# A change to a kernel

A Trainium2 kernel in raw Bass. Each change is traced through the code before it is run; then its result is given, and at the end why.

## The inputs

From the reference program:

~~~python
D_MODEL = 1024
BATCH = 1
SEQ = 256
DEPTH = 2
N_MIXERS = 2
N_HEADS = 8
HEAD_DIM = D_MODEL // N_HEADS
ATTN_WIDTH = N_HEADS * HEAD_DIM
BLOCK = 256
TOPK_BLOCKS = 3
QUERY_CHUNK = 32
CONV_WIDTH = 3
D_FF = int(math.ceil((8 * D_MODEL / 3) / 256) * 256)
N_ATTN_LAYERS = (DEPTH + 1) // 2
N_CONV_LAYERS = DEPTH // 2
EPS = 1e-6
N_A_LAYERS = DEPTH // 2
N_B_LAYERS = DEPTH - N_A_LAYERS
MIX_W = D_MODEL
MEM_LEN = 256
MEM_HEADS = 4
MEM_HEAD_DIM = 64
MEM_W = MEM_HEADS * MEM_HEAD_DIM
SEQ_MIX_W = MIX_W - MEM_W
HGRN_EXPAND = 128
HGRN_HEADS = SEQ_MIX_W // HGRN_EXPAND
HGRN_DK = HGRN_EXPAND
HGRN_DV = SEQ_MIX_W // HGRN_HEADS
HGRN_CHUNK = 64
SB_HEAD_DIM = 64
SB_HEADS = SEQ_MIX_W // SB_HEAD_DIM
SB_BLOCK = 128
A_IN_W = 4 * SEQ_MIX_W + MEM_W
B_IN_W = SEQ_MIX_W + MEM_W
N_GROUPS = 4
EXPERTS_PER_GROUP = 4
N_EXPERTS = N_GROUPS * EXPERTS_PER_GROUP
TOP_K_IN_GROUP = 2
D_EXPERT = 256
DEEPNORM_ALPHA = (2 * DEPTH) ** 0.25
DEEPNORM_BETA = (8 * DEPTH) ** -0.25
def setup_inputs(seed=0):
    out = dict(first_inputs(seed))
    for name, value in second_inputs(seed + 1).items():
        if name != "x":
            out[name + "_2"] = value
    return out
def setup_inputs(seed=0):
    import zlib
    import numpy as np
    out = dict(_drawn_inputs(seed))
    spreads = {}
    factors = {'norm_mix': 3.464,
     'norm_ffn': 4.515,
     'q_gain': 8.0,
     'k_gain': 8.0,
     'mem_2': 3.461,
     'a_gnorm_2': 8.0,
     'w_mem_kv_2': 2.999,
     'b_group_2': 8.0,
     'b_router_2': 8.0}
    for name, (base, spread) in spreads.items():
        noise = np.random.default_rng([zlib.crc32(name.encode()), seed]).standard_normal(out[name].shape)
        drawn = base * np.exp(spread * noise) if base else spread * noise
        out[name] = __import__('jax').numpy.asarray(drawn.astype(out[name].dtype))
    for name, factor in factors.items():
        out[name] = (out[name] * factor).astype(out[name].dtype)
    return out
~~~

## The kernel

This version passes the check below. Parts that the changes do not touch are left out, as marked.

~~~python
import math
from contextlib import ExitStack, contextmanager
import concourse.bass as bass
from concourse import mybir
F32 = mybir.dt.float32
F32R = mybir.dt.float32r
U8 = mybir.dt.uint8
I32 = mybir.dt.int32
ALU = mybir.AluOpType
ACT = mybir.ActivationFunctionType
AX = mybir.AxisListType
P = 128
S = 256
TT = S // P
D = 1024
KT = D // P
NC = 512
UK = 4
# ... lines 19 to 26 left out
GRP = 4
OVER = GRP - 1
NTILE = NEXP + OVER
# ... lines 30 to 38 left out
        self.sem, self.n, self.per, self.it = sem, 0, 0, None
    def value(self, ahead=0):
        return self.n + ahead if self.it is None else self.it * self.per + (self.n + ahead)
    def up(self, by=1):
        self.n += by
        return self.value()
# ... lines 45 to 73 left out
def build(nc, A, out):
    ctx = ExitStack()
    with ctx:
        def sb(name, shape, dt=F32):
            return ctx.enter_context(nc.sbuf_tensor(name, shape, dt))
        def sem(name):
            return ctx.enter_context(nc.semaphore(name))
# ... lines 81 to 86 left out
        FT = sb("features", [P, 20, S])
# ... lines 88 to 93 left out
        W = sb("scratch", [P, 41 * 256])
# ... lines 95 to 97 left out
        Z = sb("small", [P, 8 * 256])
        ah = sb("act_high", [P, 2, S], F32R)
        al = sb("act_low", [P, 2, S], F32R)
        ident = sb("ident", [P, P])
        ones = sb("ones", [P, P])
# ... lines 103 to 106 left out
        scol = sb("silu_c", [P, 8])
# ... lines 108 to 117 left out
        cring = W[:, 0:16 * 256].rearrange("p (s k n) -> p s k n", s=2, k=UK)
        accw = W[:, 16 * 256:32 * 256].rearrange("p (c n) -> p c n", n=NC)
        gb = W[:, 32 * 256:40 * 256].rearrange("p (g n) -> p g n", g=2)
        pfx = W[:, 0:6 * 256].rearrange("p (h t) -> p h t", h=HG)
        sfx = W[:, 6 * 256:12 * 256].rearrange("p (h t) -> p h t", h=HG)
        qd = W[:, 12 * 256:18 * 256].rearrange("p (h t) -> p h t", h=HG)
        kd = W[:, 18 * 256:24 * 256].rearrange("p (h t) -> p h t", h=HG)
        scD = W[:, 24 * 256:30 * 256].rearrange("p (h t) -> p h t", h=HG)
        scX = W[:, 30 * 256:33 * 256].rearrange("p (h t) -> p h t", h=HG)
        nstrict = W[:, 24 * 256:24 * 256 + 384]
        nones = W[:, 26 * 256:26 * 256 + P]
        mk = W[:, 33 * 256:37 * 256].rearrange("p (l b m) -> p l b m", l=2, b=2)
        mv = W[:, 37 * 256:41 * 256].rearrange("p (l t n) -> p l t n", l=2, t=2)
        lnv = W[:, 0:8 * 256].rearrange("p (g n) -> p g n", g=2)
        mstrict = W[:, 8 * 256:8 * 256 + 384]
        rw = W[:, 10 * 256:10 * 256 + 160].rearrange("p (k n) -> p k n", k=KT)
        rbias = W[:, 11 * 256:11 * 256 + 20]
        rt = W[:, 12 * 256:20 * 256]
# ... lines 136 to 144 left out
        rw_both = rt[:, 512:832].rearrange("p (k n) -> p k n", k=KT)
        rw_gained, rw_shifted = rw_both[:, :, 0:20], rw_both[:, :, 20:40]
        chosen_by = rt[:, 408:448].rearrange("p (t c) -> p t c", t=TT)
        uses, group_hot = chosen_by[:, :, 0:NEXP], chosen_by[:, :, NEXP:NEXP + GRP]
        least = rt[:, 2004:2020]
        in_windows = FT[:, :, :].rearrange("p (w a) t -> p w (a t)", a=4).rearrange("p w (k s) -> p w k s", s=P)
        ps = ctx.enter_context(nc.psum_tensor("ps", [P, 8, 512], F32))
        raw_loaded = [sem(f"raw_loaded{i}") for i in range(RAW)]
        cols_loaded = sem("cols_loaded")
# ... lines 154 to 160 stand in the diff
        mem_turned = sem("mem_turned")
        mem_high = sem("mem_high")
        mem_low = sem("mem_low")
        mem_stored = sem("mem_stored")
        mem_back = sem("mem_back")
        h_split = sem("h_split")
        l_split = sem("l_split")
        unit_used = sem("unit_used")
        act_step = sem("act_step")
        dve_step = sem("dve_step")
# ... lines 171 to 176 stand in the diff
        stat_ready = sem("stat_ready")
        x0_ready = sem("x0_ready")
        row0_ready = sem("row0_ready")
        xn_ready = sem("xn_ready")
        xt_ready = sem("xt_ready")
        v_ready = sem("v_ready")
# ... lines 183 to 249 left out
        scores_cleared = sem("scores_cleared")
        late_taken = sem("late_taken")
        row1_ready = sem("row1_ready")
        x0_summed = sem("x0_summed")
        x1_summed = sem("x1_summed")
# ... lines 255 to 266 stand in the diff
        def mod(which):
            return modA[:, 8 * which:8 * which + 8], modB[:, 8 * which:8 * which + 8]
        def shifted_parts(g):
            return Z[:, 512 * g:512 * g + 512].rearrange("p (k t) -> p k t", k=2)
        def ln_cols(kind, layer):
            o = C_LN + 32 * kind + 8 * layer
# ... lines 273 to 275 left out
        spare = FT[:, 16:20, :].rearrange("p k t -> p (k t)")
        def moba_wave(w):
            heads = []
            for h in (2 * w, 2 * w + 1):
                q, k, v = FT[:, h, :], FT[:, 8 + h, :], tv[:, :, h * P:(h + 1) * P]
                heads.append(dict(
                    scores=((0, P, q[:, 0:P], k[:, 0:P]), (P, 3 * P, q[:, P:S], k[:, 0:S])),
                    masked=(0, 2 * P), outs=((0, S, v[:, 0, :], 0), (P, S, v[:, 1, :], 2 * P))))
            return dict(heads=heads, w=3 * P, spans=((0, P), (P, 3 * P)), turns=((0, 0), (P, P), (2 * P, 2 * P)),
                        blk=2 * w, nb=2, rows=P, turned=[two_rows(x) for x in (W[:, 20 * 256:24 * 256], W[:, 16 * 256:20 * 256], spare, W[:, 20 * 256:24 * 256])],
                        prob=[two_rows(spare), tv[:, :, NC:2 * NC], two_rows(Z[:, 0:1024]), two_rows(Z[:, 1024:2048])][w])
        def mem_wave(l, w):
            heads = []
            for a in range(2):
                r = slice(64 * a, 64 * a + 64)
                q, k = FT[r, 18 + w, :], mk[r, l, w, :]
                v = mv[:, l, :, 128 * w + 64 * a:128 * w + 64 * a + 64]
                heads.append(dict(
                    scores=((0, S, q[:, 0:P], k), (S, 2 * S, q[:, P:S], k)), masked=(),
                    outs=((0, S, v[:, 0, :], 0), (0, S, v[:, 1, :], 2 * P))))
            places = [W[:, o * 256:o * 256 + 1024].rearrange("p (a c) -> p a c", a=2) for o in (16, 20)] if l else \
                [FT[:, 12:16, :].rearrange("p (a k) t -> p a (k t)", a=2), tv[:, :, 0:NC]]
            return dict(heads=heads, w=4 * P, spans=((0, S), (S, 2 * S)),
# ... lines 299 to 316 left out
        def sb_buf(w):
            x = FT[:, :, :].rearrange("p k t -> p (k t)")[:, 3072 + (w % 4) * 768:] if w % 4 < 2 else Z[:, (w % 4 - 2) * 1024:]
# ... lines 319 to 332 left out
        def block_decay(m):
# ... lines 334 to 336 left out
            return W[:, o:o + 1536 // m].rearrange("p (h b) -> p h b", h=HG)
# ... lines 338 to 344 left out
            return slice(3 * u, 3 * u + 3)
        def gather_bank(k):
            return ps[:, 4 + k // 2, (k % 2) * S:(k % 2 + 1) * S]
        def level_bank(l, u):
            return 4 + 2 * u
        @block.sync
# ... lines 351 to 371 stand in the diff
                u = n[0] + j
                slot = u % RAW
                if u >= RAW or hsp.it is not None:
                    sp.wait_ge(h_split, hsp.up())
                    sp.wait_ge(l_split, lsp.up())
                sp.dma_start(dst_a(raw[slot]), src_a).then_inc(raw_loaded[slot], 16)
                sp.dma_start(dst_b(raw[slot]), src_b).then_inc(raw_loaded[slot], 16)
# ... lines 379 to 384 left out
            def two_columns(wa, c0, wb, c1):
                va, vb = (w.rearrange("(k p) n -> p k n", p=P) for w in (wa, wb))
# ... lines 387 to 398 left out
            def ffn(chunks, gu, dn):
                gu(0, 0)
                n[0] += 2
                loops, rest = divmod(chunks - 1, 2)
                with looped(sp, loops, {hsp: 6, lsp: 6}) as it:
# ... lines 404 to 417 left out
            def moe(layer):
# ... lines 419 to 438 left out
                sp.wait_ge(over_ready, layer + 1)
# ... lines 440 to 451 left out
            for c in (0, 2, 1, 3, 4, 5):
                columns(A["w_qkv"][0], c * NC, NC)
                if c == 1:
                    for dst, src in ((ntri[:, :], A["k_ntri"]), (mcausal[:, :], A["k_causal"]),
                                     (levels_in, A["k_levels"])):
                        sp.dma_start(dst, src).then_inc(masks_loaded, 16)
# ... lines 458 to 468 left out
            sp.wait_ge(mem_low, 4)
            for kept, part in zip(mem_kept, (mem_h, mem_l)):
                sp.dma_start(kept, part[:, :, :].bitcast(F32)).then_inc(mem_stored, 16)
            for c0, c1 in ((4 * MIX, MIX), (MIX + FW, None), (0, None), (NC, 2 * MIX + NC), (2 * MIX, None), (3 * MIX, None)):
                if c1 is None:
                    columns(A["a_w_in_2"][0], c0, NC)
                else:
                    two_columns(A["a_w_in_2"][0], c0, A["a_w_in_2"][0], c1)
            columns(A["a_w_in_2"][0], 3 * MIX + NC, FW)
            for c in range(2):
                columns(A["w_o_2"][0], c * NC, NC)
            moe(0)
            columns(A["w_mem_kv_2"][1], 0, NC)
            w_kv, w_q = A["w_kv_shared_2"], A["b_w_in_2"][0]
            two_columns(w_q, MIX, w_kv, NC)
            columns(w_kv, 0, NC)
            columns(w_q, 0, NC)
            two_columns(w_q, NC, w_kv, MIX + NC)
            columns(w_kv, MIX, NC)
            for c in range(2):
                columns(A["w_o_2"][1], c * NC, NC)
# ... lines 490 to 492 left out
            for t in range(TT):
                sp.wait_ge(x_ready, xrd.up())
                sp.dma_start(out.rearrange("b (t p) d -> p (b t) d", p=P)[:, t, :], xs[:, t, :]).then_inc(out_done, 16)
            sp.wait_ge(out_done, 32)
        @block.gpsimd
        def _(pool):
            used = Count(ada_used)
            def ada(layer, c0, c1):
                v = A["w_ada"][layer].rearrange("(k p) n -> p k n", p=P)
                def chunk(c):
                    for q in range(2):
                        pool.wait_ge(ada_used, used.up())
                        pool.dma_start(cring[:, q, :, :], v[:, q * UK:(q + 1) * UK, bass.ds(c * NC, NC)]) \
# ... lines 506 to 511 stand in the diff
                    c0 = 5
                with looped(pool, c1 - c0, {used: 2}) as it:
                    chunk(it + c0)
            def gate_rows(layer):
                for g, c0 in enumerate((2 * D, 5 * D)):
                    pool.dma_start(gb[:, g, :], A["b_ada"][layer:layer + 1, c0:c0 + D].to_broadcast([P, D])) \
# ... lines 518 to 529 left out
            def ln_rows(kind, layer):
                pool.dma_start(lnv[:, 0, :], A[f"ln_{kind}_g_2"][layer:layer + 1, :].to_broadcast([P, D])) \
                    .then_inc(row_loaded, 16)
                pool.dma_start(lnv[:, 1, :], A[f"ln_{kind}_b_2"][layer:layer + 1, :].to_broadcast([P, D])) \
                    .then_inc(row_loaded, 16)
            def router_rows(layer):
# ... lines 536 to 539 left out
                pool.dma_start(rbias[:, 0:4], A["b_group_2"][layer:layer + 1, :].to_broadcast([P, 4])) \
                    .then_inc(row_loaded, 16)
                pool.dma_start(rbias[:, 4:20], A["b_router_2"][layer:layer + 1, :].to_broadcast([P, 16])) \
# ... lines 543 to 549 left out
            def apply_rows(turns):
                pool.wait_ge(x_ready, xrd.up())
                pool.wait_ge(xt_ready, 4 * turns - 4)
                first = {7: 1, 9: GRP + 1}
                pool.wait_ge(row_loaded, ROWS[turns])
                for t in range(TT):
                    if turns != 8:
                        pool.wait_ge(scattered, first[turns] + 2 * t)
# ... lines 558 to 563 left out
                    elif turns != 8:
                        pool.wait_ge(scattered, first[turns] + 1)
                    else:
                        pool.wait_ge(unit_used, PLAN["kv"] + 3 + 4 * t)
                    pool.tensor_tensor(xs[:, t, :], xs[:, t, :], lnv[:, 1, :], ALU.add).then_inc(ln_applied if t else pool_step, 1)
# ... lines 569 to 582 left out
        def _(act):
# ... lines 584 to 696 left out
                act.activation(xs[:, 1, :], xs[:, 1, :], ACT.Identity, bias=st[:, 7:8], scale=st[:, 5:6]).then_inc(x_ready, 1)
                act.wait_ge(x_ready, xrd.up())
            act.wait_ge(cols_loaded, 16)
            scr = Count(sc_ready)
            act.activation(scol[:, :], cols[:, C_C:C_C + 8], ACT.Exp, scale=-1.0).then_inc(sc_ready, 1)
            scr.up()
# ... lines 703 to 708 stand in the diff
            lin = [0]
            flip = [0]
            def pair(b=0, e=2):
                o = 2 * ((lin[0] + flip[0]) % 2)
                return ps[:, o + b:o + e, :]
# ... lines 714 to 717 left out
            sq, rs = Z[:, 0:1024], Z[:, 1024:2048]
# ... lines 719 to 755 left out
            def values_out(c):
                act.activation(tv[:, :, c * NC:(c + 1) * NC], pair(), ACT.Copy).then_inc(lin_evac, 1)
# ... lines 758 to 815 left out
            def ffn(ph, chunks, with_mem=False):
                def silu():
                    act.wait_ge(unit_used, used.up())
                    act.activation(Z[:, 0:512].rearrange("p (t n) -> p t n", t=2), ps[:, 0:2, 0:FW], ACT.Silu).then_inc(sil_ready, 1)
# ... lines 820 to 858 left out
            def gated_high(g):
                act.activation(hh[:, 4 * g:4 * g + 4, :], Z[:, 1024 * g:1024 * g + 1024].rearrange("p (k t) -> p k t", k=4), ACT.Copy).then_inc(hh_ready, 1)
# ... lines 861 to 897 left out
            def features(b0, nb, func, last=True, skip=0, scale=1.0):
                src = pair().rearrange("p a (b t) -> p (a b) t", t=S)[:, skip:skip + nb, :]
                act.activation(FT[:, b0:b0 + nb, :], src, func, scale=scale).then_inc(lin_evac if last else act_step, 1)
# ... lines 901 to 945 left out
            act.activation(FT[:, 6:12, :], sfx, ACT.Exp, bias=st[:, 64:65], scale=-1.0).then_inc(exp_ready, 1)
# ... lines 947 to 952 left out
            act.activation(W[:, 18 * 256:18 * 256 + 1512], W[:, 18 * 256:18 * 256 + 1512], ACT.Exp).then_inc(exp_ready, 1)
# ... lines 954 to 984 left out
            act.activation(hh[:, HG:HG + 2, :], FT[:, 18:20, :], ACT.Copy).then_inc(hh_ready, 1)
# ... lines 986 to 1029 left out
            def moe(ph, scale, shift):
# ... lines 1031 to 1057 left out
                def silu():
                    act.wait_ge(unit_used, used.up())
                    act.activation(Z[:, 0:FW], ps[:, 0, 0:FW], ACT.Silu).then_inc(sil_ready, 1)
# ... lines 1061 to 1187 left out
            for i in range(2, SBH // 2 + 3):
# ... lines 1189 to 1196 left out
                if i == 5:
                    act.activation(hh[:, HG:HG + 2, :], FT[:, 18:20, :], ACT.Copy).then_inc(hh_ready, 1)
# ... lines 1199 to 1209 left out
        def _(dve):
# ... lines 1211 to 1230 left out
            accd, usedd = Count(ada_acc), Count(ada_used)
# ... lines 1232 to 1260 left out
            dve.wait_ge(dve_step, step.up())
            dve.wait_ge(sc_ready, 1)
            dve.tensor_scalar(scol[:, :], scol[:, :], 1.0, None, ALU.add).then_inc(dve_step, 1)
            dve.wait_ge(dve_step, step.up())
            dve.reciprocal(scol[:, :], scol[:, :]).then_inc(dve_step, 1)
# ... lines 1266 to 1271 stand in the diff
                    dve.wait_ge(ada_loaded[q], 16 * (g - 3) if it is None else it * 32 + 16 * (g - 3))
                    for k in range(UK):
                        w, s = cring[:, q, k, :], scol[:, UK * q + k:UK * q + k + 1]
                        if q == k == 0:
                            i = dve.tensor_scalar(acc, w, s, None, ALU.mult)
                        else:
                            i = dve.scalar_tensor_tensor(acc, w, s, acc, ALU.mult, ALU.add)
                        i.then_inc(ada_used if k == UK - 1 else ada_acc, 1)
                        dve.wait_ge(ada_used if k == UK - 1 else ada_acc, (usedd if k == UK - 1 else accd).up())
            ft_acc = FT[:, :, :].rearrange("p (c a) t -> p c (a t)", a=2)
            def acc_of(layer, c):
                if layer == 0:
                    return ft_acc[:, c % 10, :] if c < 4 or c >= 10 else layer0_acc(c)
                return ft_acc[:, c + 2, :] if c < 8 else accw[:, c - 4, :]
            msum, mtk = Count(mod_sums), Count(mod_taken)
            def mod_cols(layer, which, bank):
                dve.wait_ge(mod_sums, msum.up())
# ... lines 1289 to 1292 left out
                dve.tensor_tensor(modB[:, o], m[:, 0:8], b[:, 0:8], ALU.add).then_inc(dve_step, 1)
                dve.wait_ge(dve_step, step.up())
                dve.tensor_tensor(modA[:, o], m[:, 8:16], b[:, 8:16], ALU.add).then_inc(dve_step, 1)
                dve.wait_ge(dve_step, step.up())
                dve.scalar_tensor_tensor(modA[:, o], modA[:, o], 1.0, gain, ALU.add, ALU.mult).then_inc(mod_taken, 1)
                dve.wait_ge(mod_taken, mtk.up())
            def mod_gate(g, bank):
                dve.wait_ge(mod_sums, msum.up())
                dve.tensor_tensor(gb[:, g, :], ps[:, bank:bank + 2, :].rearrange("p a b -> p (a b)"), gb[:, g, :], ALU.add).then_inc(mod_taken, 1)
# ... lines 1302 to 1327 left out
            def transposed_mod(scale, shift):
                for g in range(2):
                    dve.wait_ge(xt_ready, xt.up())
                    xt.up()
                    for q in range(2):
                        k = 2 * g + q
                        i = dve.tensor_scalar(Z[:, k * S:(k + 1) * S], ps[:, 4 + g, q * S:(q + 1) * S],
                                              scale[:, k:k + 1], shift[:, k:k + 1], ALU.mult, ALU.add)
# ... lines 1336 to 1340 left out
                    dve.tensor_tensor(hl[:, 2 * g:2 * g + 2, :], shifted_parts(g), hh[:, 2 * g:2 * g + 2, :].bitcast(F32),
                                      ALU.subtract).then_inc(h_ready, 1)
                    hr.up()
                for g in (2, 3):
                    low(g)
            def transposed_plain(bank=4):
# ... lines 1347 to 1368 stand in the diff
            ahead(0)
            rsr, nrm = Count(rs_ready), Count(normed)
            def qk_norm(c):
                dve.wait_ge(rs_ready, rsr.up())
                b = 4 * (0, 2, 1, 3)[c]
                f = FT[:, b:b + 4, :].rearrange("p k t -> p (k t)")
                gain = cols[:, C_KG:C_KG + 1] if c % 2 else st[:, 62:63]
                dve.scalar_tensor_tensor(f, f, gain, Z[:, 1024:2048], ALU.mult, ALU.mult).then_inc(normed, 1)
# ... lines 1377 to 1392 left out
            def probs(waves, w):
# ... lines 1394 to 1397 left out
                for t, (c0, c1) in enumerate(m["spans"]):
                    z = m["prob"][:, :, c0:c1]
                    r = st[:, 24 + 4 * b + t:28 + 4 * b:2].unsqueeze(2).to_broadcast([P, 2, c1 - c0])
# ... lines 1401 to 1452 left out
            def add_gated(g, after):
                for a in range(2):
                    for t in range(TT):
# ... lines 1456 to 1465 left out
                        dve.tensor_tensor(xs[:, t, c], xs[:, t, c], tv[:, t, c], ALU.add).then_inc(x_ready if last else x0_ready, 1)
# ... lines 1467 to 1478 left out
            def ffn(ph, chunks, weight, extra=None, first_extra=None, tail=None):
                def product(c, r=0):
                    dve.wait_ge(sil_ready, silr.up())
                    for t in range(TT):
                        sil = Z[:, t * FW:(t + 1) * FW]
                        up = ps[:, t, FW:2 * FW]
                        dve.scalar_tensor_tensor(
                            Z[:, 512 + t * FW:512 + (t + 1) * FW], sil, weight(t, c), up, ALU.mult, ALU.mult).then_inc(act_ready, 1)
# ... lines 1487 to 1544 left out
            for c in range(6):
# ... lines 1546 to 1557 left out
                if c in (2, 3):
                    f = cu[:, 4 * (c - 2):4 * (c - 1), :].rearrange("p k t -> p (k t)")
                    dve.tensor_tensor(f, f, Z[:, 1024 * (c % 2):1024 * (c % 2) + 1024], ALU.mult).then_inc(lin_taken, 1)
                    dve.wait_ge(lin_taken, ptk.up())
                    for k in range(4 * (c - 2), 4 * (c - 1)):
# ... lines 1563 to 1565 left out
                        dve.scalar_tensor_tensor(cy[:, k, 1:S], cu[:, k, 0:S - 1], w(1), cy[:, k, 1:S], ALU.mult, ALU.add).then_inc(dve_step, 1)
                        dve.wait_ge(dve_step, step.up())
                        dve.scalar_tensor_tensor(cy[:, k, 2:S], cu[:, k, 0:S - 2], w(0), cy[:, k, 2:S], ALU.mult, ALU.add).then_inc(dve_step, 1)
# ... lines 1569 to 1602 left out
            dve.scalar_tensor_tensor(sfx, f, 0.0, kd, ALU.max, ALU.add).then_inc(qk_in, 1)
            dve.wait_ge(qk_in, dkr.up())
            ahead(PLAN["a_in"] + 5)
            for m in (1, 2, 4, 8, 16, 32):
                pairs = block_decay(m).rearrange("p h (b c) -> p h b c", c=2)
                dve.tensor_tensor(block_decay(2 * m), pairs[:, :, :, 0], pairs[:, :, :, 1],
                                  ALU.add).then_inc(sums_ready if m == 32 else dve_step, 1)
# ... lines 1610 to 1632 left out
            for l in range(8):
                m = 2 ** max(l - 1, 0)
                for u in range(2):
                    hs = half_heads(u)
                    dve.wait_ge(lev_scores, levs.up())
                    if l:
                        qb, ka, nb = halves(qd[:, hs, :], m)[:, :, 1, :], halves(kk[:, hs, :], m)[:, :, 0, :], 3 * S // (2 * m)
                        dve.tensor_tensor(qb, qb, pair_decay(m, hs, 0).to_broadcast([P, nb, m]), ALU.mult).then_inc(dve_step, 1)
                        dve.wait_ge(dve_step, step.up())
                        dve.tensor_tensor(ka, ka, pair_decay(m, hs, 1).to_broadcast([P, nb, m]), ALU.mult).then_inc(dk_ready, 1)
# ... lines 1643 to 1649 left out
            dve.tensor_tensor(hl[:, HG:HG + 2, :], FT[:, 18:20, :], hh[:, HG:HG + 2, :].bitcast(F32), ALU.subtract).then_inc(ol_ready, 1)
# ... lines 1651 to 1677 left out
            def router_gain(layer):
# ... lines 1679 to 1684 left out
                if layer == 0:
                    dve.wait_ge(small_loaded, 32)
                    dve.scalar_tensor_tensor(slot_tri[:, :], ident[:, :], SLOT0, mstrict[:, 0:P], ALU.mult, ALU.add).then_inc(dve_step, 1)
                    step.up()
                    dve.tensor_tensor(join[:, :], ident[0:40, 0:20], ident[0:40, 20:40], ALU.add).then_inc(dve_step, 1)
# ... lines 1690 to 1694 left out
            def post_norm(after, last=False):
# ... lines 1696 to 1698 left out
                def quarter(t, a):
# ... lines 1700 to 1710 left out
                    dve.scalar_tensor_tensor(x, x, ALPHA, ps[:, 4 + 2 * t + a, :], ALU.mult, ALU.add).then_inc(done, 1)
                    dve.wait_ge(done, count.up())
                def quarter_stats(t, a):
                    o = 32 + 12 * t + 6 * a
                    dve.bn_stats(st[:, o:o + 6], xs[:, t, a * NC:(a + 1) * NC]).then_inc(dve_step, 1)
# ... lines 1716 to 1726 left out
                def router_terms():
                    base = rt[:, 928:948]
                    dve.wait_ge(router_shift, rsum.value(1))
                    dve.tensor_tensor(base, ps[:, 6, 20:40], rbias, ALU.add).then_inc(dve_step, 1)
# ... lines 1731 to 1754 left out
                if last:
                    dve.wait_ge(row_loaded, 368)
                    for t in range(TT):
# ... lines 1758 to 1763 left out
                        dve.scalar_tensor_tensor(x, x, st[:, 4 + t:5 + t], lnv[:, 1, :], ALU.mult, ALU.add).then_inc(x_ready, 1)
# ... lines 1765 to 1787 left out
            def sort_in():
# ... lines 1789 to 1791 left out
                for t in range(TT):
                    dve.scalar_tensor_tensor(lg[:, 20 * t:20 * t + 20], ps[:, 3, 20 * t:20 * t + 20], st[:, 4 + t:5 + t],
                                             rt[:, 960 + 20 * t:980 + 20 * t], ALU.mult, ALU.add).then_inc(dve_step, 1)
# ... lines 1795 to 1806 left out
                dve.tensor_tensor(g3(ex), g3(lg), mx.unsqueeze(2).to_broadcast([P, 10, 4]), ALU.subtract).then_inc(router_ready, 1)
# ... lines 1808 to 1818 left out
                dve.scalar_tensor_tensor(g3(negs), g3(sums[:, 2, 0:NEXP]), -4.0, group_ids[:, 24:28].unsqueeze(1).to_broadcast([P, GRP, 4]),
                                         ALU.mult, ALU.add).then_inc(dve_step, 1)
# ... lines 1821 to 1823 left out
                dve.tensor_tensor(g3(least), g3(negs), tops.unsqueeze(2).to_broadcast([P, GRP, 4]), ALU.is_equal).then_inc(dve_step, 1)
                done()
                dve.tensor_tensor(in_least, sums[:, :, 0:NEXP], least.unsqueeze(1).to_broadcast([P, 3, NEXP]), ALU.mult).then_inc(dve_step, 1)
                done()
                dve.tensor_reduce(of_least, in_least.rearrange("p r (g e) -> p r g e", e=4), AX.X, ALU.add).then_inc(dve_step, 1)
# ... lines 1829 to 1831 left out
                dve.tensor_tensor(others, others, of_least[:, TT:TT + 1, :].to_broadcast([P, TT, GRP]), ALU.add).then_inc(dve_step, 1)
# ... lines 1833 to 1835 left out
                def select(w0):
                    for t in range(TT):
                        dve.tensor_tensor(sel_r[t][:, w0 * P:(w0 + 2) * P].rearrange("p (w s) -> p w s", w=2),
                                          slots.unsqueeze(1).to_broadcast([P, 2, P]),
                                          place[:, t, w0:w0 + 2].unsqueeze(2).to_broadcast([P, 2, P]), ALU.is_equal).then_inc(sel_ready, 1)
# ... lines 1841 to 1848 left out
            def over_selection():
# ... lines 1850 to 1852 left out
                dve.tensor_scalar(over, over, -float(P), None, ALU.add).then_inc(dve_step, 1)
# ... lines 1854 to 1857 left out
            def over_start():
                many, base, last, at = rt[:, 352:356], rt[:, 360:361], rt[:, 361:362], rt[:, 468:484]
                behind, three, four = rt[:, 364:367], rt[:, 368:371], rt[:, 372:376]
                dve.tensor_reduce(many, g3(negs), AX.X, ALU.add).then_inc(dve_step, 1)
# ... lines 1862 to 1866 left out
                dve.tensor_tensor(g3(at), g3(at), many.unsqueeze(2).to_broadcast([P, GRP, 4]), ALU.mult).then_inc(dve_step, 1)
# ... lines 1868 to 1874 left out
                dve.tensor_scalar(three, group_ids[:, 28:28 + OVER], base, None, ALU.add).then_inc(dve_step, 1)
# ... lines 1876 to 1878 left out
                dve.tensor_tensor(three, three, behind, ALU.add).then_inc(dve_step, 1)
# ... lines 1880 to 1888 left out
                dve.tensor_tensor(gate, three, four[:, 0:3], ALU.add).then_inc(dve_step, 1)
# ... lines 1890 to 1893 left out
            def best_two():
# ... lines 1895 to 1899 left out
                dve.tensor_reduce(g3(beaten), pairs.rearrange("p g j i -> p g i j"), AX.X, ALU.add).then_inc(dve_step, 1)
                done()
                dve.tensor_reduce(g3(beats), pairs, AX.X, ALU.add).then_inc(dve_step, 1)
# ... lines 1903 to 1905 left out
                dve.tensor_tensor(g3(best), g3(beats), group_ids[:, 24:28].unsqueeze(1).to_broadcast([P, 10, 4]), ALU.is_gt).then_inc(dve_step, 1)
                done()
            def gates():
                sums = rt[:, 256:266]
                dve.wait_ge(exp_ready, exr.up())
                dve.tensor_reduce(sums, g3(ex), AX.X, ALU.add).then_inc(dve_step, 1)
# ... lines 1912 to 1914 left out
                dve.tensor_reduce(mx, g3(best), AX.X, ALU.add).then_inc(dve_step, 1)
# ... lines 1916 to 1921 left out
                dve.tensor_tensor(share, group_hot, by_tile(sums)[:, :, 0:1].to_broadcast([P, TT, GRP]), ALU.mult).then_inc(dve_step, 1)
# ... lines 1923 to 1925 left out
                for t in range(TT):
                    dve.tensor_tensor(g3(gate[:, t, :]), g3(best[:, 20 * t + 4:20 * t + 20]),
                                      share[:, t, :].unsqueeze(2).to_broadcast([P, 4, 4]), ALU.mult).then_inc(gates_ready if t else dve_step, 1)
                    dve.wait_ge(gates_ready if t else dve_step, (gtr if t else step).up())
            def gates_in():
# ... lines 1931 to 1933 left out
                dve.tensor_reduce(rt[:, 372:376], ps[:, 3, 128:128 + NEXP].rearrange("p (g e) -> p e g", e=4), AX.X, ALU.add).then_inc(dve_step, 1)
# ... lines 1935 to 2007 left out
            def sb_soft(w):
# ... lines 2009 to 2011 left out
                dve.scalar_tensor_tensor(nb, sb_scores(w), 0.0, nb, ALU.max, ALU.add).then_inc(dve_step, 1)
# ... lines 2013 to 2016 left out
            def sb_logs(w):
                dve.wait_ge(rest_ready, rr.up())
                dve.scalar_tensor_tensor(sb_buf(w), sb_scores(w), 0.0, nstrict.unsqueeze(1).to_broadcast([P, 2, 384]),
                                         ALU.min, ALU.add).then_inc(la_ready, 1)
# ... lines 2021 to 2033 left out
            for i in range(2, SBH // 2 + 3):
# ... lines 2035 to 2040 left out
                if i == 6:
                    dve.wait_ge(hh_ready, hhr.up())
                    dve.tensor_tensor(hl[:, HG:HG + 2, :], FT[:, 18:20, :], hh[:, HG:HG + 2, :].bitcast(F32), ALU.subtract).then_inc(ol_ready, 1)
# ... lines 2044 to 2049 left out
        def _(pe):
# ... lines 2051 to 2118 left out
            def turn_halves(fill):
                for t in range(TT):
                    pe.wait_ge(xn_ready, xn.up())
                    for g in (0, 2, 1, 3):
                        for k in range(2):
                            c = (2 * g + k) * P
                            i = pe.transpose(ps[:, 4 + g, k * S + t * P:k * S + (t + 1) * P], tv[:, t, c:c + P], ident[:, :])
# ... lines 2126 to 2128 left out
                    if t == 0:
                        keep_busy(fill, 0)
            usedd, msum, mtk = Count(ada_used), Count(mod_sums), Count(mod_taken)
            ft_acc = FT[:, :, :].rearrange("p (c a) t -> p c (a t)", a=2)
            def keep_busy(count, bank):
                for _ in range(count):
                    pe.matmul(ps[:, bank, 0:P], ones[:, :], ident[:, :], start=True, stop=True)
            def acc_of(layer, c):
                if layer == 0:
                    return ft_acc[:, c % 10, :] if c < 4 or c >= 10 else layer0_acc(c)
                return ft_acc[:, c + 2, :] if c < 8 else accw[:, c - 4, :]
            def mod_cols(layer, which, bank, cs=range(4)):
                for c in cs:
                    for q in range(4):
                        width = P if bank == 3 else 1
                        i = pe.matmul(ps[:, bank, 4 * c + q:4 * c + q + width], acc_of(layer, 6 * which + c)[:, q * P:(q + 1) * P],
                                      ones[:, 0:width], start=True, stop=True)
                if c == 3:
                    i.then_inc(mod_sums, 1)
                    msum.up()
            def mod_gate(layer, g, bank):
                for c in range(2):
# ... lines 2151 to 2183 stand in the diff
            sqs, rsr = Count(sq_sum), Count(rs_ready)
            def square_sums():
                for a in range(2):
                    i = pe.matmul(ps[:, 4 + a, :], ones[:, :], Z[:, a * 512:(a + 1) * 512], start=True, stop=True)
                i.then_inc(sq_sum, 1)
                sqs.up()
# ... lines 2190 to 2192 left out
            def scores(waves, banks, w):
                for a, m in enumerate(waves[w]["heads"]):
                    bank = score_banks(w, banks)[:, a, :]
                    for c0, c1, x, y in m["scores"]:
                        i = pe.matmul(bank[:, c0:c1], x, y, start=True, stop=not m["masked"], skip_group_check=True)
                        if m["masked"]:
                            i = pe.matmul(bank[:, c1 - P:c1], ident[:, :], mcausal[:, :], start=False, stop=True,
                                          skip_group_check=True)
                i.then_inc(s_ready, 1)
                sr.up()
            def mem_scores(l, evacuated):
                pe.wait_ge(lin_evac, evacuated)
                for w in range(2):
                    for a, m in enumerate(MEM[l][w]["heads"]):
                        for c0, c1, x, y in m["scores"]:
                            i = pe.matmul(ps[:, 4 + 2 * w + a, c0:c1], x, y, start=True, stop=True, skip_group_check=True)
# ... lines 2209 to 2211 left out
            def mem_turns(l, w):
                pe.wait_ge(p_ready, pr.up())
                for a in range(2):
                    for x, y in MEM[l][w]["turns"]:
                        i = pe.transpose(ps[:, 4 + 2 * w + a, y:y + P], MEM[l][w]["prob"][:, a, x:x + P], ident[:, :])
# ... lines 2217 to 2313 left out
            pe.wait_ge(ada_used, usedd.up(4))
# ... lines 2315 to 2329 left out
            pe.wait_ge(ada_used, usedd.up(8))
# ... lines 2331 to 2417 left out
            def ffn_gate(layer):
                pe.wait_ge(ada_used, usedd.up(4))
                mod_gate(layer, 1, 0)
            ffn("ffn0", NFF, before_last=lambda: ffn_gate(0))
            pe.wait_ge(ada_used, usedd.up(8))
# ... lines 2423 to 2426 left out
            for c in range(6):
                if c == 1:
                    pe.wait_ge(ada_used, usedd.up(4))
                    mod_gate(1, 0, 4)
                if c == 2:
                    pe.wait_ge(ada_used, usedd.up(4))
                elif c == 3:
                    pe.wait_ge(ada_used, usedd.up(4))
# ... lines 2435 to 2447 left out
            def mem_block(q, b, pair):
# ... lines 2449 to 2451 left out
                for k in range(UK):
                    m_h, m_l, w_h, w_l = mem_h[:, UK * q + k, :], mem_l[:, UK * q + k, :], wh[u][:, k, :], wl[u][:, k, :]
                    first, last = q == k == 0 and b % 2 == 0, q == 1 and k == UK - 1
# ... lines 2455 to 2590 left out
            def router():
# ... lines 2592 to 2603 left out
                for t in range(TT):
                    i = pe.matmul(ps[:, 3, 20 * t:20 * t + 20], router_out[:, t * P:(t + 1) * P], join[:, :], start=True, stop=True,
                                  skip_group_check=True)
# ... lines 2607 to 2612 left out
            def moe():
# ... lines 2614 to 2644 left out
                def other_windows():
                    pe.wait_ge(gather_taken, gtk.up(KT - 2))
# ... lines 2647 to 2667 left out
                def sel_turn():
                    pe.wait_ge(gather_taken, gtk.up(KT))
# ... lines 2670 to 2703 left out
                def down(c):
                    first, last = c % GRP == 0, c % GRP == GRP - 1 or c == NTILE - 1
# ... lines 2706 to 2784 left out
            def sb_outs(w):
# ... lines 2786 to 2788 left out
                for a in range(2):
# ... lines 2790 to 2792 left out
                    j = pe.matmul(o[:, P:S], tv[:, 1, 64 * h:64 * h + 64], nb[:, S:S + P], start=False, stop=True,
                                  skip_group_check=True)
# ... lines 2795 to 2862 left out
~~~

## The check

Each version is built for the chip and then run in the instruction-level simulator with its race detector on. The run must end, and the outputs must be finite and agree with the reference within bounds. A version can fail by a data race, a semaphore race, a deadlock, NaN or inf, wrong values, a read of memory that it has not written, or a refusal by the build. The simulator fills memory that was never written with NaN and refuses most reads of bytes that still belong to an earlier tile.

## Change 1, to the kernel above

~~~diff
--- before.py
+++ after.py
@@ -154,7 +154,7 @@
         small_loaded = sem("small_loaded")
         masks_loaded = sem("masks_loaded")
         x_loaded = sem("x_loaded")
-        ada_first = [sem(f"ada_first{i}") for i in range(6)]
+        ada_first = [sem(f"ada_first{i}") for i in range(KT)]
         ada_loaded = [sem(f"ada_loaded{i}") for i in range(2)]
         row_loaded = sem("row_loaded")
         mem_loaded = sem("mem_loaded")
@@ -171,6 +171,9 @@
         ada_used = sem("ada_used")
         ada_acc = sem("ada_acc")
         sc_ready = sem("sc_ready")
+        wide_ready = sem("wide_ready")
+        mod_rows_low = sem("mod_rows_low")
+        mod_rows_high = sem("mod_rows_high")
         mod_sums = sem("mod_sums")
         mod_taken = sem("mod_taken")
         root_ready = sem("root_ready")
@@ -255,12 +258,11 @@
         mem_kept = [nc.dram_tensor(f"mem_kept_{name}", [P, KT, S], F32, kind="Internal").ap() for name in ("high", "low")]
         block = ctx.enter_context(nc.Block())
         used_until = PLAN["end"]
-        first_halves = [cring[:, 0, :, :], cring[:, 1, :, :],
-                        W[:, 16 * 256:24 * 256].rearrange("p (k n) -> p k n", k=UK),
-                        W[:, 24 * 256:32 * 256].rearrange("p (k n) -> p k n", k=UK),
-                        Z[:, :].rearrange("p (k n) -> p k n", k=UK),
-                        FT[:, 8:16, :].rearrange("p (k a) t -> p k (a t)", k=UK),
-                        cring[:, 0, :, :], cring[:, 1, :, :]]
+        first_rows = [cring[:, 0, :, :].rearrange("p k n -> p (k n)"), cring[:, 1, :, :].rearrange("p k n -> p (k n)"),
+                      W[:, 16 * 256:24 * 256], W[:, 24 * 256:32 * 256], Z[:, :], FT[:, 8:16, :].rearrange("p k t -> p (k t)"),
+                      FT[:, 0:8, :].rearrange("p k t -> p (k t)"), cring[:, 1, :, :].rearrange("p k n -> p (k n)")]
+        silu_wide = W[:, 32 * 256:33 * 256].rearrange("p (k m) -> p k m", k=KT)
+        mod_rows = FT[:, 0:2, :].rearrange("p a t -> p (a t)")
         levels_in = FT[:, 16:20, :].rearrange("p a t -> p (a t)")
         def layer0_acc(c):
             return accw[:, c - 4 if c < 6 else c - 2, :]
@@ -351,21 +353,18 @@
         def _(sp):
             xr = A["x"].rearrange("b (t p) d -> p (b t) d", p=P)
             wa = A["w_ada"][0].rearrange("(k p) n -> p k n", p=P)
-            def first_ada(h):
-                c, q = divmod(h, 2)
-                sp.dma_start(first_halves[h], wa[:, q * UK:(q + 1) * UK, c * NC:(c + 1) * NC]) \
-                    .then_inc(ada_first[h % 6], 16)
+            def first_ada(k):
+                sp.dma_start(first_rows[k], wa[:, k, 0:4 * NC]).then_inc(ada_first[k], 16)
             sp.dma_start(cols[:, :], A["cols"]).then_inc(cols_loaded, 16)
             first_ada(0)
             first_ada(1)
             sp.dma_start(xs[:, :, :], xr).then_inc(x_loaded, 16)
             for dst, src in ((ident[:, :], A["k_ident"]), (ones[:, :], A["k_ones"])):
                 sp.dma_start(dst, src).then_inc(small_loaded, 16)
-            for h in range(2, 6):
-                first_ada(h)
-            for h in range(6, 8):
-                sp.wait_ge(ada_used, h - 5)
-                first_ada(h)
+            for k in range(2, 7):
+                first_ada(k)
+            sp.wait_ge(ada_used, 1)
+            first_ada(7)
             hsp, lsp = Count(h_split), Count(l_split)
             n = [0]
             def load(src_a, src_b, dst_a, dst_b, j=0):
@@ -506,6 +505,7 @@
                             .then_inc(ada_loaded[q], 16)
                 if layer == c0 == 0:
                     used.n = 5
+                    pool.wait_ge(ada_used, 7)
                     chunk(4)
                     pool.wait_ge(unit_used, PLAN["qkv"] + 1)
                     gate_rows(0)
@@ -703,6 +703,8 @@
             act.wait_ge(x_loaded, 16)
             act.wait_ge(dve_step, 2)
             rms_stats(True)
+            act.wait_ge(ada_used, 7)
+            act.activation(mod_rows[:, 0:256], ps[:, 2, 0:256], ACT.Copy).then_inc(mod_rows_low, 1)
             ahead(-2)
             transposed_mod(*mod(0), 1)
             ahead(0)
@@ -1266,6 +1268,7 @@
             dve.wait_ge(dve_step, step.up())
             dve.tensor_tensor(scol[:, :], scol[:, :], cols[:, C_C:C_C + 8], ALU.mult).then_inc(dve_step, 1)
             dve.wait_ge(dve_step, step.up())
+            dve.tensor_copy(silu_wide, scol[:, :].unsqueeze(2).to_broadcast([P, KT, 32])).then_inc(wide_ready, 1)
             def ada(layer, c, acc, it=None, parts=(0, 1)):
                 g = 12 * layer + c
                 for q in parts:
@@ -1347,22 +1350,10 @@
                 for g in range(4):
                     low(g, bank)
                 xt.n += 4
-            def first_ada(h):
-                acc = acc_of(0, h // 2)
-                dve.wait_ge(ada_first[h % 6], 32 if h >= 6 else 16)
-                for k in range(UK):
-                    w, s = first_halves[h][:, k, :], scol[:, UK * (h % 2) + k:UK * (h % 2) + k + 1]
-                    if k == 0 and h in (0, 2, 4, 6):
-                        i = dve.tensor_scalar(acc, w, s, None, ALU.mult)
-                    else:
-                        i = dve.scalar_tensor_tensor(acc, w, s, acc, ALU.mult, ALU.add)
-                    i.then_inc(ada_used if k == UK - 1 else ada_acc, 1)
-                    dve.wait_ge(ada_used if k == UK - 1 else ada_acc, (usedd if k == UK - 1 else accd).up())
-            for h in (0, 1, 2):
-                first_ada(h)
+            usedd.up(7)
             rms_apply()
-            for h in (4, 5, 6, 7):
-                first_ada(h)
+            dve.wait_ge(ada_used, 7)
+            dve.tensor_copy(mod_rows[:, 256:512], ps[:, 2, 256:512]).then_inc(mod_rows_high, 1)
             ahead(-2)
             mod_cols(0, 0, 3)
             transposed_mod(*mod(0))
@@ -2151,33 +2142,32 @@
                     i = pe.matmul(ps[:, bank + c, :], ones[:, :], acc_of(layer, 6 * g + 4 + c), start=True, stop=True)
                 i.then_inc(mod_sums, 1)
                 msum.up()
-            def first_cols(c, q, first):
-                return ps[:, 3, 4 * c + q:4 * c + q + 1], dict(start=first, stop=False, skip_group_check=True)
-            def first_sums(c):
-                for q in range(4):
-                    o, flags = first_cols(c, q, c == q == 0)
-                    i = pe.matmul(o, acc_of(0, c)[:, q * P:(q + 1) * P], ones[:, 0:1], **flags)
-                return i
-            def first_direct(c):
-                h = 2 * c + 1
-                pe.wait_ge(ada_first[h % 6], 32 if h >= 6 else 16)
-                for q in range(4):
-                    for k in range(UK):
-                        o, flags = first_cols(c, q, False)
-                        i = pe.matmul(o, first_halves[h][:, k, q * P:(q + 1) * P], scol[:, UK + k:UK + k + 1], **flags)
-                return i
+            def first_products(k):
+                pe.wait_ge(ada_first[k], 16)
+                for c in range(4):
+                    i = pe.matmul(ps[32 * c:32 * c + 32, 2, :], silu_wide[:, k, :], first_rows[k][:, c * NC:(c + 1) * NC],
+                                  start=k == 0, stop=k == KT - 1, skip_group_check=True)
+                if k:
+                    i.then_inc(ada_used, 1)
+                    usedd.up()
             pe.wait_ge(small_loaded, 32)
-            pe.wait_ge(ada_used, usedd.up(2))
-            first_sums(0)
-            first_direct(1)
-            pe.wait_ge(ada_used, usedd.up())
-            first_sums(1)
+            pe.wait_ge(wide_ready, 1)
+            for k in range(4):
+                first_products(k)
+                keep_busy(4, 0)
             pe.wait_ge(xn_ready, xn.up())
             transposes(tv)
-            pe.wait_ge(ada_used, usedd.up(2))
-            first_sums(2)
-            pe.wait_ge(ada_used, usedd.up(2))
-            first_sums(3).then_inc(mod_sums, 1)
+            for k in range(4, KT):
+                first_products(k)
+                keep_busy(3, 0)
+            for q in range(4):
+                if q == 0:
+                    pe.wait_ge(mod_rows_low, 1)
+                if q == 2:
+                    pe.wait_ge(mod_rows_high, 1)
+                i = pe.matmul(ps[:, 3, 0:16].rearrange("p (c q) -> p q c", q=4)[:, q, :], mod_rows[:, q * P:(q + 1) * P], ident[:, 0:P:32],
+                              start=q == 0, stop=q == 3, skip_group_check=True)
+            i.then_inc(mod_sums, 1)
             msum.up()
             keep_busy(10, 0)
             pe.wait_ge(mod_taken, mtk.up())
~~~

### Trace

**Step 1. The hunks.**
- `ada_first` grows from 6 to 8 semaphores (`KT` = 1024/128).
- New semaphores are `wide_ready`, `mod_rows_low` and `mod_rows_high`.
- `first_halves` becomes `first_rows`: eight [128, 2048] views, one per row block k. `silu_wide` is W columns 32\*256 to 33\*256. `mod_rows` is FT[:, 0:2].
- SP loads rows 0 to 6 without a wait, and row 7 after `ada_used` 1.
- Pool gains a wait on `ada_used` 7.
- ACT copies ps bank 2, columns 0:256, into `mod_rows`.
- DVE writes `silu_wide`, drops its seven `first_ada` passes and copies bank 2, columns 256:512.
- PE does the products into bank 2 and turns the rows into bank 3, columns 0:16.

**Step 2. Loads and shapes.** `wa[:, k, 0:4 * NC]` is [128, 2048]. Each destination is 2048 floats wide: `cring[:, q]` is 4\*512, `W[:, 16*256:24*256]` is 2048, Z is 8\*256, and FT[:, 8:16] and FT[:, 0:8] are 8\*256. Row 0 takes W 0:2048, row 1 takes W 2048:4096, and rows 2 and 3 take W 4096:8192. Row 7 reuses row 1's place. Every `ada_first[k]` is raised once by 16 and waited at 16, so no two transfers share a count.

**Step 3. Is row 1 free when row 7 lands?** `if k: i.then_inc(ada_used, 1)` gives no increment at k=0 and the value 1 at k=1. The Trainium skill's TensorE page says matmuls start and complete in program order, so the increment on c=3 covers c=0..2. SP's `sp.wait_ge(ada_used, 1)` therefore follows the last read of row 1.

**Step 4. The count of `ada_used`.** k=1..7 raises it to 7. PE's `usedd` advances seven times; the old path was 2+1+2+2, also 7. DVE skips with `usedd.up(7)` and waits for the real 7 before it can add more. Pool has `used.n = 5`, so `chunk(4)` waits 6 and 7, after the new wait at 7. DVE's next increment needs Pool's load and lies behind DVE's own wait at 7. No foreign increment can meet the waits of SP, Pool or ACT. `accd` and the increments of `ada_acc` disappear together, 21 of each.

**Step 5. `silu_wide`.** DVE waits for the product that finishes `scol`, then copies a [P, 8, 32] broadcast into 256 floats. PE waits `wide_ready` 1 before k=0. The region is the start of `gb`, whose row DMA follows Pool's wait at `ada_used` 7, so it comes after PE's last read. It stops where `mk` begins, at 33\*256. The ACT scratch inside `rms_stats` is left out and is not judged.

**Step 6. The products.** lhsT is [128, 32] and rhs is [128, 512]. The output is 32 partitions from 0, 32, 64 or 96, all legal column tiles, and one full bank. At k=0 each of the four matmuls has `start` set. Does c=1 clear the bits of c=0? The zero region is bank × written quadrants, and the quadrants are disjoint, so it does not. k=4 adds into all four, and k=7 stops. `keep_busy` writes bank 0 from `ones` and `ident`, after `small_loaded` 32. The sum over k of scol[p, k]·w[k\*128+p, n] is the wanted vector, repeated on 32 partitions.

**Step 7. FT and Z.** Row 6 lands in FT[:, 0:8], formerly the accumulators of c=0..3. `mod_rows` overwrites part of it only after `ada_used` 7, past the read at k=6. Z holds row 4, and `transposed_mod` writes Z only after ACT and DVE have each passed the wait at 7. DVE reuses ft_acc 0 and 1 for chunks 10 and 11; `mod_cols(0, 0, 3)` waits `mod_sums`, raised after PE has read `mod_rows`. The body of `ahead` is partly unseen. `ada(0, 4)` may write W 4096 on, which is row 2, and it too lies after the wait at 7.

**Step 8. Order of progress.** PE does k=0..3, then waits `xn_ready`. ACT's `rms_stats(True)` stands before its wait at 7, and DVE's `rms_apply()` before its own, so neither waits on products 4..7 first. SP needs only k=1 before going on to row 7. The new waits form no cycle.

**Step 9. The turn into bank 3.** lhsT is `mod_rows[:, q*P:(q+1)*P]`, and rhs `ident[:, 0:P:32]` is [128, 4], picking rows 0, 32, 64 and 96. The output view has columns 4c+q, the layout of the removed `first_cols`. q=0 starts and clears the bank's bits. q=1..3 address other columns with clear bits and overwrite them. q=0,1 read columns 0:256 after `mod_rows_low`; q=2,3 read 256:512 after `mod_rows_high`. All 128 rows are finite and written, so the zeros of `ident` meet no NaN.

**Step 10. The two evacuations of bank 2.** ACT reads `ps[:, 2, 0:256]` and DVE reads `ps[:, 2, 256:512]`. Both wait only for `ada_used` 7, and nothing orders one against the other. The bytes are disjoint and both accesses are reads, so no memory value depends on their order. The Trainium skill's PSUM page nevertheless counts reads against reads in one bank × quadrant as a collision, with error 1004 and wrong data on the chip. Each copy spans all four quadrants, so overlap is possible in every one. Whether this simulator's detector applies that rule to two reads is not shown by the printed lines. This suspicion stays open.

**Step 11. Later reuse of bank 2.** PE has waited for both copies before its final turn, so any later PE write to bank 2 is ordered after both reads.

**Step 12. Weighing.** Counts, shapes, places and accumulation agree. The one live fault is the unordered ACT and DVE reads of bank 2, which would count as B if the detector treats two reads as a bank conflict. A detector that asks for at least one write, or for overlapping bytes, lets it through. The riskiest new access otherwise is row 7 over row 1, closed by `sp.wait_ge(ada_used, 1)`. The forecast leans narrowly to a pass, with B as the alternative.

Verdict before the run: it passes the check (chance of passing: 60 in 100).

### Result

The version failed with a data race.

~~~text
PsumBankConflict: PSUM bank conflict (core 0): Activation READ(ps) and the earlier DVE READ(ps) both use PSUM bank 2, partitions 0-31, and nothing orders them: the earlier instruction is DVE instruction #51 and engine Activation is only synchronized with DVE instructions through #50.
Prior Instruction I-3005 : DVE TensorCopy wait:S[ada_used]>=7 out=[dt.float32@features_set+256:[[5120, 128], [1, 256]]] in=[dt.float32@ps_set+1280:[[4096, 128], [1, 256]]]  update:S[mod_rows_high]++1
Current Instruction I-1259 : ACT Activation wait:S[ada_used]>=7 out=[dt.float32@features_set:[[5120, 128], [1, 256]]] in=[dt.float32@ps_set+1024:[[4096, 128], [1, 256]], 0, 1, 0] func=ActivationFunctionType.Copy  update:S[mod_rows_low]++1
~~~

## Trying a fix

Step 10 found this. ACT's I-1259 reads bank 2 at ps+1024, DVE's I-3005 (#51) at ps+1280, both behind `ada_used` 7; ACT is synchronized with DVE only through #50. One copy must wait for the other's semaphore; `mod_rows_low` already marks ACT's completion.

~~~diff
--- before.py
+++ after.py
@@ -1354,4 +1354,5 @@
             rms_apply()
             dve.wait_ge(ada_used, 7)
+            dve.wait_ge(mod_rows_low, 1)
             dve.tensor_copy(mod_rows[:, 256:512], ps[:, 2, 256:512]).then_inc(mod_rows_high, 1)
             ahead(-2)
~~~

DVE now reads bank 2 only after ACT's read has completed. `mod_rows_low` rises once, so no count shifts. ACT's copy needs the seven products and `rms_stats(True)`, and DVE has passed `rms_apply()` before the new wait, so no cycle appears. PE still waits for both copies before its final turn. What remains is a fault hidden later, in the turn into bank 3 or in the left-out `ahead` bodies; a pass is likely. Chance of passing: 82 in 100.

The patched version passed the check.

The run confirms that `mod_rows_low` orders the two reads and that no fault behind them failed the check; the patched version was not run on a chip. The bodies of `rms_stats`, `rms_apply` and `ahead` are left out, so that no cycle runs through them is borne out by the run and not by the printed lines. The patch cures the conflict and keeps the split, giving up the overlap of the two copies. The forecast's "the seven products" is wrong: `ada_used` 7 counts seven increments, for k=1 to 7, but stands for eight row blocks, since k=0 raises nothing.

## Why change 1 failed

The deciding rule is in the Trainium skill's PSUM page: two engines may not access one bank × 32-partition quadrant at once, reads against reads included, even at disjoint columns. Before the change the sums stood in SBUF accumulators or went straight into bank 3, so these lines had no split read of bank 2.

A chip would likely be harmed too (not run): for overlapping ScalarE and VectorE reads the page reports status 1004 and mostly wrong data.

The trace in hindsight. Step 10 left the matter open on "Whether this simulator's detector applies that rule to two reads is not shown". Step 12 used that doubt to lean to a pass, supposing a detector that "asks for at least one write, or for overlapping bytes". Nothing printed supports such a detector. The check fails a version for a data race, and the rule that step 10 had cited goes by bank × quadrant, not by address. With two identical waits on `ada_used` and no semaphore between the copies, that was enough to lean to a failure on this pair.

Step 10's remark that "no memory value depends on their order" holds only if the reads do not coincide; on the chip colliding reads can return wrong data, as the same step goes on to say.

Recounted, these numbers of the other steps hold: seven increments of `ada_used`, 21 dropped `ada_acc` increments, 2048-float rows, and Pool's waits at 6 and 7.

To carry over. When a change splits the evacuation of one PSUM bank between ScalarE and VectorE, look for a semaphore that orders the two reads; disjoint columns do not separate them. Without such an order, only a different bank or different quadrants do.
